# A change to a kernel

A Trainium2 kernel in Tile. Each change is traced through the code before it is run; then its result is given, and at the end why.

## The inputs

From the reference program:

~~~python
D_MODEL = 2048
BATCH = 1
SEQ = 256
DEPTH = 1
HEAD_DIM = 64
FOX_HEADS = D_MODEL // (2 * HEAD_DIM)
SWA_Q_HEADS = D_MODEL // (2 * HEAD_DIM)
SWA_KV_HEADS = SWA_Q_HEADS // 4
D_MIX = (FOX_HEADS + SWA_Q_HEADS) * HEAD_DIM
WINDOW = 128
SWA_BLOCK = WINDOW
Q_BLOCK = 128
D_FF = 5632
ROPE_THETA = 10000.0
EPS = 1e-6
SPLIT_SIZES = (
    FOX_HEADS * HEAD_DIM,
    FOX_HEADS * HEAD_DIM,
    FOX_HEADS * HEAD_DIM,
    FOX_HEADS,
    SWA_Q_HEADS * HEAD_DIM,
    SWA_KV_HEADS * HEAD_DIM,
    SWA_KV_HEADS * HEAD_DIM,
)
D_IN_PROJ = sum(SPLIT_SIZES)
SPLIT_POINTS = tuple(int(v) for v in np.cumsum(SPLIT_SIZES)[:-1])
kernel_name = "hybrid_fox_swa_sink_macaron"
_drawn_inputs = setup_inputs
def setup_inputs(seed: int = 0) -> dict:
    key = jax.random.key(seed)
    ks = jax.random.split(key, 24)
    f32 = jnp.float32
    def w(k, shape, fan_in):
        return jax.random.normal(k, shape, f32) * (fan_in ** -0.5)
    def gain(k, shape):
        return 1.0 + 0.02 * jax.random.normal(k, shape, f32)
    x = jax.random.normal(ks[0], (BATCH, SEQ, D_MODEL), f32)
    positions = jnp.broadcast_to(jnp.arange(SEQ, dtype=jnp.int32), (BATCH, SEQ))
    return {
        "x": x,
        "positions": positions,
        "norm_ffn1_g": gain(ks[1], (DEPTH, D_MODEL)),
        "ffn1_w_gate": w(ks[2], (DEPTH, D_MODEL, D_FF), D_MODEL),
        "ffn1_w_up": w(ks[3], (DEPTH, D_MODEL, D_FF), D_MODEL),
        "ffn1_w_down": w(ks[4], (DEPTH, D_FF, D_MODEL), D_FF),
        "norm_mix_g": gain(ks[5], (DEPTH, D_MODEL)),
        "w_in": w(ks[6], (DEPTH, D_MODEL, D_IN_PROJ), D_MODEL),
        "b_forget": 0.1 * jax.random.normal(ks[7], (DEPTH, FOX_HEADS), f32),
        "fox_q_norm_g": gain(ks[8], (DEPTH, HEAD_DIM)),
        "fox_k_norm_g": gain(ks[9], (DEPTH, HEAD_DIM)),
        "swa_q_norm_g": gain(ks[10], (DEPTH, HEAD_DIM)),
        "swa_k_norm_g": gain(ks[11], (DEPTH, HEAD_DIM)),
        "swa_sinks": 0.5 * jax.random.normal(ks[12], (DEPTH, SWA_Q_HEADS), f32),
        "out_norm_fox_g": gain(ks[13], (DEPTH, FOX_HEADS * HEAD_DIM)),
        "out_norm_swa_g": gain(ks[14], (DEPTH, SWA_Q_HEADS * HEAD_DIM)),
        "w_out": w(ks[15], (DEPTH, D_MIX, D_MODEL), D_MIX),
        "norm_ffn2_g": gain(ks[16], (DEPTH, D_MODEL)),
        "ffn2_w_gate": w(ks[17], (DEPTH, D_MODEL, D_FF), D_MODEL),
        "ffn2_w_up": w(ks[18], (DEPTH, D_MODEL, D_FF), D_MODEL),
        "ffn2_w_down": w(ks[19], (DEPTH, D_FF, D_MODEL), D_FF),
    }
def setup_inputs(seed=0):
    import zlib
    import numpy as np
    out = dict(_drawn_inputs(seed))
    spreads = {}
    factors = {'norm_ffn1_g': 5.153,
     'b_forget': 3.38,
     'fox_q_norm_g': 8.0,
     'fox_k_norm_g': 8.0,
     'swa_q_norm_g': 5.567,
     'swa_k_norm_g': 6.031,
     'swa_sinks': 41.767,
     'out_norm_fox_g': 112.254,
     'out_norm_swa_g': 117.55,
     'norm_ffn2_g': 29.043}
    for name, (base, spread) in spreads.items():
        noise = np.random.default_rng([zlib.crc32(name.encode()), seed]).standard_normal(out[name].shape)
        drawn = base * np.exp(spread * noise) if base else spread * noise
        out[name] = __import__('jax').numpy.asarray(drawn.astype(out[name].dtype))
    for name, factor in factors.items():
        out[name] = (out[name] * factor).astype(out[name].dtype)
    return out
~~~

## The kernel

This version passes the check below.

~~~python
from contextlib import ExitStack, nullcontext
import numpy as np
import concourse.bass as bass
import concourse.tile as tile
from concourse import mybir
from concourse._compat import with_exitstack
F32 = mybir.dt.float32
F32R = mybir.dt.float32r
I32 = mybir.dt.int32
BF16 = mybir.dt.bfloat16
AF = mybir.ActivationFunctionType
ALU = mybir.AluOpType
AX = mybir.AxisListType
P = 128
D = 2048
SEQ = 256
NT = SEQ // P
KD = D // P
FF = 5632
KF = FF // P
HD = 64
NH = 16
NKV = 4
EPS = 1e-6
WARM = 10
NSW = 16 + NH * HD + 2 * NKV * HD
SWC = NSW // 4
NEG = -3.0e38
REUSE = "tile"
MANUAL = {mybir.EngineType.DVE, mybir.EngineType.Activation, mybir.EngineType.SP}
NX = (2, 2, 2)
NB = FF // 512
UNITS = ["D" * 8, "DDSDSSDD"] + ["DSDSDSSD"] * (NB - 2)
FORMS = ((0, 1), (0, 2), (0, 3), (0, 4))
PLAN = [("U", 0)] + [x for b in range(1, NB) for x in (("U", b), ("D", (b - 1,)))][:-1] + [("D", (NB - 2, NB - 1))]
ADDER = "dve"
NSTAGE = 2
C_ID, C_ONE, C_TRI, C_MSK, C_INVF = 0, 128, 256, 384, 896
C_END = 928
V_G1, V_GM, V_G2, V_GF, V_GS = 0, 16, 32, 48, 56
V_BF, V_SINK, V_SQ, V_SK, V_FQ, V_FK = 64, 80, 96, 160, 224, 225
V_END = 226
TWO_PI = 2.0 * np.pi
INV_2PI = float(np.float32(1.0 / TWO_PI))
RND = 1.5 * 2.0**23
def _short(x, bits):
    m, e = np.frexp(x)
    return float(np.ldexp(np.round(np.ldexp(m, bits)), e - bits))
P1 = _short(TWO_PI, 12)
P2 = _short(TWO_PI - P1, 12)
P3 = float(np.float32(TWO_PI - P1 - P2))
def _residue(x):
    r = x - TWO_PI * np.round(x / TWO_PI)
    a = _short(r, 12)
    return a, float(np.float32(r - a))
Q1A, Q1B = _residue(2.0**9)
Q2A, Q2B = _residue(2.0**20)
@with_exitstack
def hybrid_layer(ctx: ExitStack, tc: tile.TileContext, a: dict, out: bass.AP):
    nc = tc.nc
    keep = ctx.enter_context(tc.tile_pool(name="keep", bufs=1))
    sp = ctx.enter_context(tc.tile_pool(name="sp", bufs=1))
    hold = ctx.enter_context(tc.tile_pool(name="hold", bufs=1))
    ring = ctx.enter_context(tc.tile_pool(name="ring", bufs=1))
    ps = ctx.enter_context(tc.tile_pool(name="ps", bufs=2, space=bass.MemoryType.PSUM))
    def keep_ring(name, dt):
        return [ring.tile([P, 2048], dt, name="%s%d" % (name, i)) for i in range(2)]
    def acc_pair():
        return [ps.tile([P, 512], F32, tag="acc", name="acc", bufs=6) for _ in range(NT)]
    def small_ps():
        return ps.tile([P, 512], F32, tag="sm", name="sm", bufs=2)
    def score_ps():
        return ps.tile([P, 512], F32, tag="acc", name="sc", bufs=6)
    SLOT = 2048
    rings = [keep_ring("raw", F32), keep_ring("whi", F32R), keep_ring("wlo", F32R)]
    extra = [[], [], []]
    turn = [0, 0, 0]
    def slot(i):
        slots = rings[i] + extra[i]
        turn[i] = (turn[i] + 1) % len(slots)
        return slots[turn[i]]
    half = [0]
    def weights(src):
        n = src.shape[1] // 2
        at = half[0] = (half[0] + 1) % 4
        raw, hi, lo = (r[at // 2][:, at % 2 * 1024 : at % 2 * 1024 + 1024] for r in rings)
        if n % 512:
            raw, hi, lo = (t.rearrange("p (k n) -> p k n", k=2)[:, :, :n] for t in (raw, hi, lo))
            src = src.rearrange("p (k n) -> p k n", k=2)
        nc.sync.dma_start(raw, src)
        parts(hi, lo, raw)
        return tuple(r[at // 2][:, at % 2 * 1024 : at % 2 * 1024 + 1024] for r in rings[1:])
    def parts(hi, lo, src):
        nc.scalar.copy(hi, src)
        nc.vector.tensor_tensor(out=lo, in0=src, in1=hi.bitcast(F32), op=ALU.subtract)
    def cols_of(t):
        return [t[:, i * 512 : i * 512 + 512] for i in range(t.shape[1] // 512)]
    def load(src, pieces=1):
        raw = slot(0)
        n = SLOT // pieces
        for i in range(pieces):
            nc.sync.dma_start(raw[:, i * n : i * n + n], src[:, i * n : i * n + n])
        return raw
    def prepare(kind, raw, pieces=1):
        hi, lo = slot(1), slot(2)
        if kind == "D":
            n = SLOT // pieces
            for i in range(pieces):
                m = slice(i * n, i * n + n)
                parts(hi[:, m], lo[:, m], raw[:, m])
            return list(zip(cols_of(hi), cols_of(lo)))
        sums, hs, ls = slot(0), slot(1), slot(2)
        tt = nc.vector.tensor_tensor
        nc.scalar.copy(hi[:, :1536], raw[:, :1536])
        tt(
            out=sums[:, :1024].rearrange("p (j n) -> p j n", j=2),
            in0=raw.rearrange("p (j n) -> p j n", j=4)[:, 0:3:2, :],
            in1=raw[:, 1536:2048].unsqueeze(1).broadcast_to([P, 2, 512]), op=ALU.add,
        )
        nc.scalar.copy(hs[:, :1024], sums[:, :1024])
        tt(out=sums[:, 1024:1536], in0=sums[:, 0:512], in1=raw[:, 1024:1536], op=ALU.add)
        tt(out=sums[:, 1536:2048], in0=sums[:, 1024:1536], in1=raw[:, 512:1024], op=ALU.add)
        nc.scalar.copy(hs[:, 1024:], sums[:, 1024:])
        tt(out=lo[:, :1536], in0=raw[:, :1536], in1=hi[:, :1536].bitcast(F32), op=ALU.subtract)
        tt(out=ls, in0=sums, in1=hs.bitcast(F32), op=ALU.subtract)
        return list(zip(cols_of(hi)[:3], cols_of(lo)[:3])) + list(zip(cols_of(hs), cols_of(ls)))
    def pipeline(steps):
        free, n = len(rings[1]) + len(extra[1]), 0
        turn[:] = [-1] * 3
        for step in [None] + steps:
            if step is not None:
                step["mm"](step["w"])
                free += step["need"]
                for f in step["after"]:
                    f()
            while n < len(steps) and steps[n]["need"] <= free:
                nxt = steps[n]
                nxt["w"] = nxt["prep"]()
                free -= nxt["need"]
                n += 1
            for f in step["late"] if step is not None else ():
                f()
    cst = keep.tile([P, C_END], F32, name="cst")
    vec = keep.tile([P, 256], F32, name="vec")
    pos = keep.tile([P, NT], I32, name="pos")
    hold.tile([P, 214], F32, name="pad")
    h = hold.tile([P, NT, D], F32, name="h")
    ident = cst[:, C_ID : C_ID + P]
    ones = cst[:, C_ONE : C_ONE + P]
    tri = cst[:, C_TRI : C_TRI + P]
    m_swa = cst[:, C_MSK : C_MSK + SEQ]
    m_fox = cst[:, C_MSK + SEQ : C_MSK + 2 * SEQ]
    m_caus = m_fox[:, P:SEQ]
    nc.scalar.dma_start(vec[:, :V_END], a["vec"])
    def half_u(i):
        return hold.tile([P, 8, 2, SEQ], F32R, tag="u%d" % i, name="u%d" % i, bufs=1)
    def new_u():
        halves = [half_u(0), half_u(1)]
        return lambda k: halves[k // 8][:, k % 8]
    def tiles_of(t):
        return lambda k: t[:, k]
    def mean_rsqrt(pool, ssq, n, width, tag):
        x = pool.tile([P, n], F32, tag=tag + "x", name=tag + "x")
        y = pool.tile([P, n], F32, tag=tag + "y", name=tag + "y")
        t = pool.tile([P, n], F32, tag=tag + "t", name=tag + "t")
        nc.vector.tensor_scalar(
            out=x, in0=ssq, scalar1=1.0 / width, scalar2=EPS, op0=ALU.mult, op1=ALU.add
        )
        nc.vector.tensor_scalar(
            out=t.bitcast(I32), in0=x.bitcast(I32), scalar1=1, scalar2=None,
            op0=ALU.logical_shift_right,
        )
        nc.vector.tensor_scalar(
            out=y.bitcast(I32), in0=t.bitcast(I32), scalar1=-1.0, scalar2=float(0x5F3759DF),
            op0=ALU.mult, op1=ALU.add,
        )
        for _ in range(3):
            nc.vector.tensor_tensor(out=t, in0=y, in1=y, op=ALU.mult)
            nc.vector.scalar_tensor_tensor(
                out=t, in0=t, scalar=-0.5, in1=x, op0=ALU.mult, op1=ALU.mult
            )
            nc.vector.scalar_tensor_tensor(
                out=y, in0=t, scalar=1.5, in1=y, op0=ALU.add, op1=ALU.mult
            )
        return y
    def split_scaled(dst, src, gain):
        nc.scalar.mul(dst[:, 0, :], src, gain)
        nc.vector.scalar_tensor_tensor(
            out=dst[:, 1, :], in0=src, scalar=gain, in1=dst[:, 0, :].bitcast(F32),
            op0=ALU.mult, op1=ALU.subtract,
        )
    def add_squares(ssq, src, first):
        if first:
            nc.scalar.activation(ssq, src, AF.Square)
            return
        sq = sp.tile([P, 2, SEQ], F32, tag="sqh", name="sqh", bufs=2)
        nc.scalar.activation(sq, src, AF.Square)
        nc.gpsimd.tensor_tensor(out=ssq, in0=ssq, in1=sq, op=ALU.add)
    def rstd_tokens(ssq, width, tag):
        pb = small_ps()
        for t in range(NT):
            for i in range(2):
                nc.tensor.matmul(
                    pb[:, t : t + 1], lhsT=ssq[:, i, t * P : (t + 1) * P], rhs=ones[:, 0:1],
                    start=(i == 0), stop=(i == 1),
                )
        return mean_rsqrt(sp, pb[:, :NT], NT, width, tag)
    def mm3(o, shi, slo, mhi, mlo, start, stop):
        nc.tensor.matmul(o, lhsT=shi, rhs=mhi, start=start, stop=False)
        nc.tensor.matmul(o, lhsT=shi, rhs=mlo, start=False, stop=False)
        nc.tensor.matmul(o, lhsT=slo, rhs=mhi, start=False, stop=stop)
    def token_major(acc, u, nk, src_w, width=512, then=()):
        for kg in range(nk // 2):
            with tc.high_priority():
                hi, lo = weights(src_w[kg])
            for k, t in [(k, t) for k in range(2) for t in range(NT)]:
                kk = kg * 2 + k
                m = slice(k * 512, k * 512 + width)
                ts_ = slice(t * P, (t + 1) * P)
                mm3(
                    acc[t][:, :width], u(kk)[:, 0, ts_], u(kk)[:, 1, ts_], hi[:, m], lo[:, m],
                    start=(kk == 0), stop=(kk == nk - 1),
                )
            if kg == 1:
                for f in then:
                    f()
    def into_rows(src, c, finish):
        for i in range(2):
            bt = small_ps()
            for j in range(2):
                for t in range(NT):
                    m = slice((2 * i + j) * P, (2 * i + j + 1) * P)
                    nc.tensor.transpose(bt[:, j * SEQ + t * P : j * SEQ + (t + 1) * P], src[:, t, m], ident)
            finish(4 * c + 2 * i, bt.rearrange("p (j t) -> p j t", j=2))
    def group(kind, p, st, form, R, Q, wts, first, last, edge):
        def stat(k, t):
            a = st(k)
            return a[:, 0, t * P : (t + 1) * P], a[:, 1, t * P : (t + 1) * P]
        k = 2 * p
        if kind == "D":
            order = [(i, t) for i in range(4) for t in range(NT)]
            if last:
                order.sort(key=lambda it: it[1])
            for i, t in order:
                j = i // 2
                kk = k + (0, 1, 1, 0)[i]
                mm3(
                    R[t][j], *stat(kk, t), *wts[i],
                    start=first and i % 2 == 0, stop=last and i % 2 == 1,
                )
            return
        fm = [(form[:, i, 0, :], form[:, i, 1, :]) for i in range(4)]
        for bank, sh, i, own in (
            (Q[0], stat(k, 0), 0, True), (R[0][0], stat(k + 1, 0), 1, False), (R[0][1], fm[0], 2, False),
            (Q[1], fm[3], 3, True), (Q[3], fm[2], 4, True), (Q[2], fm[1], 5, True),
            (R[1][0], stat(k + 1, 1), 6, False),
        ):
            mm3(bank, *sh, *wts[i], start=own and edge[0], stop=own and edge[1])
    def block(kinds, ids, st, forms, prep, after, R, Q):
        steps, count, ns = [], {"S": 0, "D": 0}, kinds.count("S")
        for n, kind in enumerate(kinds):
            p = ids[kind][count[kind]]
            count[kind] += 1
            def mm(wts, n=n, kind=kind, p=p, edge=(count["S"] == 1, count["S"] == ns)):
                if n == 0:
                    R.extend(acc_pair() for _ in range(NT))
                if kind == "S" and not Q:
                    Q.extend(acc_pair() + [small_ps(), small_ps()])
                group(kind, p, st, forms.get(p), R, Q, wts, n == 0, n == len(kinds) - 1, edge)
            then = list(after.get(n, ()))
            if kind == "S" and count["S"] == ns:
                then += after["sums"]
            if n == len(kinds) - 1:
                then += after["end"]
            steps.append({
                "late": after.get(("late", n), ()), "need": 2 if kind == "S" else 1, "mm": mm, "after": then,
                "prep": lambda kind=kind, p=p: prep(kind, p),
            })
        return steps
    def mix(r, x):
        a11, a12, a21, a22 = r[:, 0, :P], r[:, 1, :P], r[:, 0, P:], r[:, 1, P:]
        for o_, in0, in1 in (
            (x[:, 3], a21, a22), (x[:, 1], x[:, 3], a11), (x[:, 2], a11, a21),
        ):
            nc.vector.tensor_tensor(out=o_, in0=in0, in1=in1, op=ALU.subtract)
        nc.vector.tensor_tensor(out=x[:, 0], in0=x[:, 1], in1=a12, op=ALU.add)
    def mix_parts(x, ax):
        parts(ax[:, :, 0, :], ax[:, :, 1, :], x)
    def mix_tiles():
        return (
            sp.tile([P, 2, SEQ], F32, tag="sqh", name="r", bufs=2),
            sp.tile([P, 4, P], F32, tag="sqh", name="x", bufs=2),
        )
    def ffn(pool, u, rm, wgu, wd, first=None, done=None, out=None):
        fu = {p: pool.tile([P, 4, 2, P], F32R, name="fu%d" % p) for p in range(len(FORMS))}
        stt, tt = nc.vector.scalar_tensor_tensor, nc.vector.tensor_tensor
        steps, pend, rows, rms, held = [], [], {}, [rm], {}
        def flush():
            while pend:
                pend.pop(0)()
        def split_into(b):
            def f(k, v):
                if k == 0:
                    rows[b] = pool.tile([P, 4, 2, SEQ], F32R, tag="hT", name="hT", bufs=2)
                hs = rows[b][:, k : k + 2, :, :]
                nc.scalar.copy(hs[:, :, 0, :], v)
                tt(out=hs[:, :, 1, :], in0=v, in1=hs[:, :, 0, :].bitcast(F32), op=ALU.subtract)
            return f
        def sums_of(p):
            r, held[p] = mix_tiles()
            for j in range(2):
                v = u(2 * p + j)
                tt(out=r[:, j], in0=v[:, 0, :].bitcast(F32), in1=v[:, 1, :].bitcast(F32), op=ALU.add)
            mix(r, held[p])
        def unit(b):
            kinds = UNITS[b]
            ns = kinds.count("S")
            R, Q, got = [], [], {}
            def sums():
                s = got["s"] = pool.tile([P, NT, 512], F32, tag="s", name="s", bufs=1)
                x = sp.tile([P, 512], F32, tag="sqh", name="x", bufs=2)
                y = sp.tile([P, 512], F32, tag="sqh", name="y", bufs=2)
                got["up"] = (y, x)
                nc.scalar.copy(s[:, 0, :], Q[0])
                tt(out=x, in0=Q[2], in1=s[:, 0, :], op=ALU.add)
                tt(out=y, in0=Q[1], in1=x, op=ALU.subtract)
                tt(out=s[:, 1, :], in0=Q[3], in1=x, op=ALU.add)
                tt(out=x, in0=Q[1], in1=s[:, 1, :], op=ALU.subtract)
            def end():
                rm = rms[-1]
                if not got:
                    got["s"] = pool.tile([P, NT, 512], F32, tag="s", name="s", bufs=1)
                s = got["s"]
                up = got.get("up")
                for t in range(NT):
                    if up:
                        tt(out=s[:, t, :], in0=R[t][0], in1=s[:, t, :], op=ALU.add)
                    nc.scalar.activation(s[:, t, :], s[:, t, :] if up else R[t][0], AF.Silu, scale=rm[:, t : t + 1])
                    if up:
                        tt(out=up[t], in0=R[t][1], in1=up[t], op=ALU.add)
                for t in range(NT):
                    stt(
                        out=s[:, t, :], in0=up[t] if up else R[t][1], scalar=rm[:, t : t + 1], in1=s[:, t, :],
                        op0=ALU.mult, op1=ALU.mult,
                    )
                pend.append(lambda: into_rows(s, 0, split_into(b)))
            after = {1: [flush], "sums": [sums], "end": [end]}
            for p, (b_, n) in enumerate(FORMS):
                if b_ == b:
                    after.setdefault(n, []).append(lambda p=p: sums_of(p))
                    after.setdefault(("late", n), []).append(lambda p=p: mix_parts(held[p], fu[p]))
            prep = lambda kind, p: prepare(kind, load(wgu[b][p]))
            if b == 0 and first is not None:
                prep = first[0]
                for c in range(4):
                    after.setdefault(min(3 + c, 5), []).append(lambda c=c: first[1](c))
                after.setdefault(6, []).append(lambda: rms.append(first[2]()))
            return block(kinds, {"S": range(ns), "D": range(ns, 8)}, u, fu, prep, after, R, Q)
        def down(blocks, final):
            steps = []
            for cp in range(2):
                R = []
                def end(R=R, cp=cp):
                    c0 = 2 * cp * 512
                    for t in range(NT):
                        if ADDER == "dma" and not final:
                            st = pool.tile([P, 1024], F32, tag="st", name="st", bufs=NSTAGE)
                            for j in range(2):
                                nc.scalar.mul(st[:, j * 512 : j * 512 + 512], R[t][j], 0.5)
                            nc.gpsimd.dma_start(h[:, t, c0 : c0 + 1024], st, accum_op=ALU.add)
                            continue
                        for j in range(2):
                            last = out is not None and final and cp == 1 and (t, j) == (1, 1)
                            for a0, n in ((0, 256), (256, 256)) if last else ((0, 512),):
                                c = c0 + j * 512 + a0
                                o_ = h[:, t, c : c + n]
                                stt(out=o_, in0=R[t][j][:, a0 : a0 + n], scalar=0.5, in1=o_, op0=ALU.mult, op1=ALU.add)
                                if out is not None and final:
                                    q = nc.gpsimd if cp == 0 else nc.scalar if a0 else nc.sync
                                    q.dma_start(out[:, t, c : c + n], o_)
                    if final and done is not None:
                        pend.extend(f for j in range(2) for f in done(2 * cp + j))
                steps += block(
                    "D" * (2 * len(blocks)), {"D": range(2 * len(blocks))},
                    lambda k: rows[blocks[k // 4]][:, k % 4], {},
                    lambda kind, p, cp=cp: prepare(kind, load(wd[cp][2 * blocks[p // 2] + p % 2])),
                    {1: [flush], "end": [end]}, R, [],
                )
            return steps
        for n, (what, arg) in enumerate(PLAN):
            steps += unit(arg) if what == "U" else down(arg, n == len(PLAN) - 1)
        with tc.manual_schedule(engines=MANUAL) if MANUAL else nullcontext():
            pipeline(steps)
        return pend
    def residual(c, acc, scale):
        cs = slice(c * 512, (c + 1) * 512)
        for t in range(NT):
            sc = scale if isinstance(scale, float) else scale[:, t : t + 1]
            nc.vector.scalar_tensor_tensor(
                out=h[:, t, cs], in0=acc[t], scalar=sc, in1=h[:, t, cs], op0=ALU.mult, op1=ALU.add
            )
    def squares(ssq, c, pool=None):
        for t in range(NT):
            if pool is None:
                sq = sp.tile([P, 512], F32, tag="sqh", name="sqh", bufs=2)
            else:
                sq = pool.tile([P, NT, 512], F32, tag="s", name="sq", bufs=1)[:, 0]
            nc.scalar.activation(sq, h[:, t, c * 512 : (c + 1) * 512], AF.Square, accum_out=ssq[:, t, c : c + 1])
    def next_u(u, ssq, gcol, c):
        cs = slice(c * 512, (c + 1) * 512)
        squares(ssq, c)
        def finish(k, v):
            for j in range(2):
                split_scaled(u(k + j), v[:, j, :], vec[:, gcol + k + j : gcol + k + j + 1])
        return lambda: into_rows(h[:, :, cs], c, finish)
    def rstd_blocks(ssq, tag):
        tot = sp.tile([P, NT], F32, tag=tag + "s", name=tag + "s")
        nc.vector.tensor_reduce(out=tot, in_=ssq, axis=AX.X, op=ALU.add)
        return mean_rsqrt(sp, tot, NT, D, tag)
    u1 = new_u()
    with tc.tile_pool(name="f1", bufs=1) as fp:
        for i, (nm, dt) in enumerate((("rawx", F32), ("whix", F32R), ("wlox", F32R))):
            extra[i] = [fp.tile([P, 2048], dt, name=nm + str(j)) for j in range(NX[i])]
        xs = [fp.tile([P, 4, 2, SEQ], F32, tag="hT", name="xs%d" % i, bufs=2) for i in range(2)]
        zero = fp.tile([P, 512], BF16, tag="s", name="zero", bufs=1)
        nc.vector.memset(zero, 0.0)
        nc.scalar.mul(zero[:, 0:2], zero[:, 2:4], 1.0)
        warm = small_ps()
        for i in range(WARM):
            nc.tensor.matmul(warm, lhsT=zero[:, 0:P], rhs=zero, start=True, stop=True)
        def early(kind, p):
            xc = xs[p // 4][:, p % 4]
            nc.sync.dma_start(xc, a["xT"][p])
            for j in range(2):
                k = 2 * p + j
                split_scaled(u1(k), xc[:, j, :], vec[:, V_G1 + k : V_G1 + k + 1])
            w = prepare("D", load(a["wgu1"][0][p], (4, 2)[p] if p < 2 else 1), (4, 2)[p] if p < 2 else 1)
            if 3 <= p < 7:
                cs = slice((p - 3) * 512, (p - 2) * 512)
                nc.sync.dma_start(h[:, :, cs], a["x"].rearrange("t p d -> p t d")[:, :, cs])
            if p == 7:
                nc.sync.dma_start(cst, a["cst"])
                nc.sync.dma_start(pos, a["pos"])
            return w
        ss1 = sp.tile([P, NT, 4], F32, tag="ssb", name="ss1", bufs=2)
        um = new_u()
        ssm = sp.tile([P, NT, 4], F32, tag="ssb", name="ssm", bufs=2)
        then = ffn(
            fp, u1, None, a["wgu1"], a["wd1"], (early, lambda c: squares(ss1, c, fp), lambda: rstd_blocks(ss1, "rm")), lambda c: [next_u(um, ssm, V_GM, c)],
        )
    extra = [[], [], []]
    rm = rstd_blocks(ssm, "rm")
    with tc.tile_pool(name="mix", bufs=1) as mp:
        ap_ = mp
        n2 = NT * 32
        pf = ap_.tile([P, 32], F32, name="pf")[:, :NT]
        nc.vector.tensor_copy(pf, pos)
        ang = ap_.tile([P, NT, 32], F32, name="ang")
        invf = cst[:, C_INVF : C_INVF + 32]
        for t in range(NT):
            nc.vector.tensor_scalar_mul(ang[:, t, :], invf, pf[:, t : t + 1])
        ang = ang.rearrange("p t j -> p (t j)")
        part = ap_.tile([P, 3, n2], F32, tag="sq", name="part")
        cnt = ap_.tile([P, 2, n2], F32, tag="pr", name="cnt", bufs=2)
        tmp = ap_.tile([P, 3, n2], F32, tag="qp", name="tmp", bufs=2)
        def rounded(dst, src, magic, scale=1.0):
            nc.vector.tensor_scalar(out=dst, in0=src, scalar1=scale, scalar2=magic, op0=ALU.mult, op1=ALU.add)
            nc.vector.tensor_scalar(out=dst, in0=dst, scalar1=-magic, scalar2=None, op0=ALU.add)
        def reduced(x, k):
            rounded(k, x, RND, INV_2PI)
            for c in (P1, P2, P3):
                nc.vector.scalar_tensor_tensor(out=x, in0=k, scalar=-c, in1=x, op0=ALU.mult, op1=ALU.add)
        rounded(tmp[:, 0, :], ang, RND * 2.0**20)
        rounded(tmp[:, 1, :], ang, RND * 2.0**9)
        nc.vector.tensor_tensor(out=part[:, 0, :], in0=ang, in1=tmp[:, 1, :], op=ALU.subtract)
        nc.vector.tensor_tensor(out=tmp[:, 1, :], in0=tmp[:, 1, :], in1=tmp[:, 0, :], op=ALU.subtract)
        nc.vector.tensor_scalar_mul(cnt[:, 0, :], tmp[:, 1, :], 2.0**-9)
        nc.vector.tensor_scalar_mul(cnt[:, 1, :], tmp[:, 0, :], 2.0**-20)
        nc.vector.tensor_scalar_mul(part[:, 1, :], cnt[:, 0, :], Q1A)
        nc.vector.tensor_scalar_mul(part[:, 2, :], cnt[:, 1, :], Q2A)
        reduced(part, tmp)
        red = part[:, 0, :]
        for i in (1, 2):
            nc.vector.tensor_tensor(out=red, in0=red, in1=part[:, i, :], op=ALU.add)
        for i, q in ((0, Q1B), (1, Q2B)):
            nc.vector.scalar_tensor_tensor(
                out=red, in0=cnt[:, i, :], scalar=q, in1=red, op0=ALU.mult, op1=ALU.add
            )
        reduced(red, tmp[:, 0, :])
        pi_in = 3.1415925
        nc.vector.tensor_scalar(out=red, in0=red, scalar1=pi_in, scalar2=-pi_in, op0=ALU.min, op1=ALU.max)
        nc.vector.scalar_tensor_tensor(
            out=part[:, 1, :], in0=red, scalar=-1.0, in1=red, op0=ALU.mult, op1=ALU.max
        )
        nc.vector.tensor_scalar(
            out=part[:, 1, :], in0=part[:, 1, :], scalar1=-1.0, scalar2=float(np.pi / 2), op0=ALU.mult, op1=ALU.add
        )
        trig = ap_.tile([P, 2, NT, 32], F32, name="trig")
        nc.scalar.activation(trig.rearrange("p s t j -> p s (t j)"), part[:, 0:2, :], AF.Sin)
        sin_, cos_ = trig[:, 0], trig[:, 1]
        def rope_tables(name, gcol):
            g = vec[:, gcol : gcol + HD]
            ga = g[:, 0:32].unsqueeze(1).broadcast_to([P, NT, 32])
            gb = g[:, 32:64].unsqueeze(1).broadcast_to([P, NT, 32])
            tb = ap_.tile([P, 4, NT, 32], F32, name=name)
            for i, (x, y) in enumerate(((cos_, ga), (sin_, gb), (cos_, gb), (sin_, ga))):
                nc.vector.tensor_tensor(out=tb[:, i], in0=x, in1=y, op=ALU.mult)
            return tb
        tq = rope_tables("tq", V_SQ)
        tk = rope_tables("tk", V_SK)
        nsink = ap_.tile([P, 32], F32, name="nsink")[:, :NH]
        nc.vector.tensor_scalar_mul(nsink, vec[:, V_SINK : V_SINK + NH], -1.0)
        def softmax_pv(scores, mask, vals, dst, nsk=None, paired=False):
            s0 = ap_.tile([P, 4, P], F32, tag="s0", name="s0", bufs=2)
            s1_ = ap_.tile([P, 4, SEQ], F32, tag="s1", name="s1", bufs=2)
            if paired:
                bs = [score_ps() for _ in range(2)]
                for g in range(2):
                    for b in range(2):
                        scores(2 * b + g, 0, bs[b][:, g * P : (g + 1) * P])
                for b in range(2):
                    nc.vector.tensor_tensor(
                        out=s0[:, 2 * b : 2 * b + 2, :], in0=bs[b][:, : 2 * P].rearrange("p (j k) -> p j k", j=2),
                        in1=m_caus.unsqueeze(1).broadcast_to([P, 2, P]), op=ALU.add,
                    )
                bs = [score_ps() for _ in range(2)]
                for g in range(2):
                    for b in range(2):
                        scores(2 * b + g, 1, bs[b][:, g * SEQ : (g + 1) * SEQ])
            else:
                b0 = score_ps()
                for j in range(4):
                    scores(j, 0, b0[:, j * P : (j + 1) * P])
                nc.vector.tensor_tensor(
                    out=s0, in0=b0.rearrange("p (j k) -> p j k", j=4),
                    in1=m_caus.unsqueeze(1).broadcast_to([P, 4, P]), op=ALU.add,
                )
            for jj in range(2):
                if paired:
                    b1 = bs[jj]
                else:
                    b1 = score_ps()
                    for j in range(2):
                        scores(2 * jj + j, 1, b1[:, j * SEQ : (j + 1) * SEQ])
                nc.vector.tensor_tensor(
                    out=s1_[:, 2 * jj : 2 * jj + 2, :], in0=b1.rearrange("p (j k) -> p j k", j=2),
                    in1=mask.unsqueeze(1).broadcast_to([P, 2, SEQ]), op=ALU.add,
                )
            nm = ap_.tile([P, 2, 4], F32, tag="nm", name="nm", bufs=3)
            for i, s in ((0, s0), (1, s1_)):
                nc.vector.tensor_reduce(out=nm[:, i, :], in_=s, axis=AX.X, op=ALU.max, negate=True)
            den = ap_.tile([P, 2, 4], F32, tag="den", name="den", bufs=3)
            if nsk is not None:
                nb = nsk.unsqueeze(1).broadcast_to([P, 2, 2, 2])
                by4 = lambda x: x.rearrange("p i (b g) -> p i b g", b=2)
                nc.vector.tensor_tensor(out=by4(nm), in0=by4(nm), in1=nb, op=ALU.min)
            for i, s in ((0, s0), (1, s1_)):
                for j in range(4):
                    nc.scalar.activation(
                        s[:, j, :], s[:, j, :], AF.Exp, bias=nm[:, i, j : j + 1],
                        accum_out=den[:, i, j : j + 1],
                    )
            if nsk is not None:
                es = ap_.tile([P, 2, 4], F32, tag="es", name="es", bufs=3)
                nc.vector.tensor_tensor(out=by4(es), in0=by4(nm), in1=nb, op=ALU.subtract)
                nc.scalar.activation(es, es, AF.Exp)
                nc.vector.tensor_tensor(out=den, in0=den, in1=es, op=ALU.add)
            rd = ap_.tile([P, 2, 4], F32, tag="rd", name="rd", bufs=3)
            nc.vector.reciprocal(rd, den)
            for i, s in ((0, s0), (1, s1_)):
                for j in range(4):
                    nc.vector.tensor_scalar_mul(s[:, j, :], s[:, j, :], rd[:, i, j : j + 1])
            p0 = ap_.tile([P, 4, SEQ], F32, tag="p0", name="p0", bufs=1)
            p1 = ap_.tile([P, 4, P], F32, tag="p1", name="p1", bufs=1)
            for to, src in (
                (p0[:, :, 0:P], s0), (p0[:, :, P:SEQ], s1_[:, :, 0:P]), (p1, s1_[:, :, P:SEQ]),
            ):
                bt = small_ps()
                for j in range(4):
                    nc.tensor.transpose(bt[:, j * P : (j + 1) * P], src[:, j, :], ident)
                nc.scalar.copy(to, bt.rearrange("p (j k) -> p j k", j=4))
            bo = small_ps()
            for j in range(4):
                rows = slice(j % 2 * HD, j % 2 * HD + HD)
                c0 = j // 2 * SEQ
                nc.tensor.matmul(bo[rows, c0 : c0 + SEQ], lhsT=vals(0, j), rhs=p0[:, j, :], start=True, stop=False)
                nc.tensor.matmul(bo[rows, c0 + P : c0 + SEQ], lhsT=vals(1, j), rhs=p1[:, j, :], start=False, stop=True)
            nc.scalar.copy(dst, bo.rearrange("p (a t) -> p a t", a=2))
        prs = ap_.tile([P, NT, NSW], F32, tag="prs", name="prs")
        for c in range(4):
            acc = acc_pair()
            token_major(acc, um, KD, a["ws"][c], SWC, then=then)
            then = []
            for t in range(NT):
                nc.scalar.mul(prs[:, t, c * SWC : (c + 1) * SWC], acc[t][:, :SWC], rm[:, t : t + 1])
        def fox_mm(hf, i):
            acc = acc_pair()
            token_major(acc, um, KD, a["wf"][hf, i])
            return acc
        accq = fox_mm(0, 0)
        z = ap_.tile([P, NT, NH], F32, name="z")
        za = ap_.tile([P, NT, NH], F32, name="za")
        nc.vector.tensor_tensor(
            out=z, in0=prs[:, :, 0:NH], in1=vec[:, V_BF : V_BF + NH].unsqueeze(1).broadcast_to([P, NT, NH]), op=ALU.add
        )
        nc.vector.scalar_tensor_tensor(out=za, in0=z, scalar=-1.0, in1=z, op0=ALU.mult, op1=ALU.min)
        nc.scalar.activation(za, za, AF.Exp)
        nc.vector.tensor_scalar_add(za, za, 1.0)
        nc.scalar.activation(za, za, AF.Ln)
        nc.vector.scalar_tensor_tensor(out=z, in0=z, scalar=0.0, in1=za, op0=ALU.min, op1=ALU.subtract)
        cf = ap_.tile([P, NT, NH], F32, name="cf")
        pc = small_ps()
        nc.tensor.matmul(pc[:, 0:NH], lhsT=tri, rhs=z[:, 0, :], start=True, stop=True)
        nc.tensor.matmul(pc[:, NH : 2 * NH], lhsT=ones, rhs=z[:, 0, :], start=True, stop=False)
        nc.tensor.matmul(pc[:, NH : 2 * NH], lhsT=tri, rhs=z[:, 1, :], start=False, stop=True)
        nc.vector.tensor_copy(cf.rearrange("p t j -> p (t j)"), pc[:, 0 : 2 * NH])
        nqk = NH + NKV
        ssw = ap_.tile([P, NT, nqk], F32, name="ssw")
        for t in range(NT):
            for aa in range(2):
                n = nqk // 2
                sq = ap_.tile([P, n * HD], F32, tag="sq", name="sq")
                nc.scalar.activation(sq, prs[:, t, NH + aa * n * HD : NH + (aa + 1) * n * HD], AF.Square)
                nc.vector.tensor_reduce(
                    out=ssw[:, t, aa * n : (aa + 1) * n], in_=sq.rearrange("p (j e) -> p j e", e=HD),
                    axis=AX.X, op=ALU.add,
                )
        rw = mean_rsqrt(ap_, ssw.rearrange("p t j -> p (t j)"), NT * nqk, HD, "rw")
        rw = rw.rearrange("p (t j) -> p t j", t=NT)
        nc.vector.tensor_scalar_mul(rw[:, :, 0:NH], rw[:, :, 0:NH], HD**-0.5)
        ap_.tile([P, 96], F32, name="mpad")
        def unit_tile(shape, dt, name):
            return ap_.tile(shape, dt, tag="aT", name=name, bufs=3)
        qk = [unit_tile([P, 5, SEQ], F32, "qk%d" % aa) for aa in range(2)]
        for t in range(NT):
            qr = ap_.tile([P, nqk, HD], F32, tag="pr", name="qr", bufs=2)
            tr = ap_.tile([P, NH, 32], F32, tag="sq", name="tr")
            pq = prs[:, t, NH : NH + nqk * HD].rearrange("p (j e) -> p j e", e=HD)
            for j0, nj, tb in ((0, NH, tq), (NH, NKV, tk)):
                js = slice(j0, j0 + nj)
                x1, x2 = pq[:, js, 0:32], pq[:, js, 32:64]
                tab = [tb[:, i, t].unsqueeze(1).broadcast_to([P, nj, 32]) for i in range(4)]
                for es_, xa, ta, xb, tb_, op in (
                    (slice(0, 32), x1, tab[0], x2, tab[1], ALU.subtract),
                    (slice(32, 64), x2, tab[2], x1, tab[3], ALU.add),
                ):
                    o_ = qr[:, js, es_]
                    w_ = tr[:, 0:nj, :]
                    nc.vector.tensor_tensor(out=o_, in0=xa, in1=ta, op=ALU.mult)
                    nc.vector.tensor_tensor(out=w_, in0=xb, in1=tb_, op=ALU.mult)
                    nc.vector.tensor_tensor(out=o_, in0=o_, in1=w_, op=op)
            rb_ = rw[:, t, :].unsqueeze(2).broadcast_to([P, nqk, HD])
            ts_ = slice(t * P, (t + 1) * P)
            for aa in range(2):
                qp = ap_.tile([P, 5, P], F32, tag="qp", name="qp", bufs=2)
                for dst, j0, n in ((qp[:, 0:4, :], aa * 8, 8), (qp[:, 4:5, :], NH + 2 * aa, 2)):
                    nc.vector.tensor_tensor(
                        out=dst.rearrange("p g (b e) -> p b g e", b=2),
                        in0=qr[:, j0 : j0 + n, :].rearrange("p (b g) e -> p b g e", b=2),
                        in1=rb_[:, j0 : j0 + n, :].rearrange("p (b g) e -> p b g e", b=2), op=ALU.mult,
                    )
                bt, bk = small_ps(), small_ps()
                for g in range(5):
                    o_ = bt[:, g * P : (g + 1) * P] if g < 4 else bk[:, 0:P]
                    nc.tensor.transpose(o_, qp[:, g, :], ident)
                nc.scalar.copy(qk[aa][:, 0:4, ts_], bt.rearrange("p (g k) -> p g k", g=4))
                nc.vector.tensor_copy(qk[aa][:, 4, ts_], bk[:, 0:P])
        osw = ap_.tile([P, 8, SEQ], F32, name="osw")
        sss = ap_.tile([P, 2, SEQ], F32, name="sss")
        v0 = NH + nqk * HD
        def window_unit(n):
            aa, i = n // 2, n % 2
            def sc(j, blk, o_):
                rows = slice(j // 2 * HD, j // 2 * HD + HD)
                nk = SEQ if blk else P
                nc.tensor.matmul(
                    o_, lhsT=qk[aa][rows, 2 * i + j % 2, blk * P : (blk + 1) * P], rhs=qk[aa][rows, 4, 0:nk],
                    start=True, stop=True,
                )
            def val(kb, j):
                c0 = v0 + (2 * aa + j // 2) * HD
                return prs[:, kb, c0 : c0 + HD]
            dst = osw[:, 4 * aa + i : 4 * aa + i + 3 : 2, :]
            nsk = nsink.rearrange("p (k g) -> p k g", g=4)[:, 2 * aa : 2 * aa + 2, 2 * i : 2 * i + 2]
            softmax_pv(sc, m_swa, val, dst, nsk, paired=True)
            add_squares(sss, dst, n == 0)
        ofx = ap_.tile([P, 8, SEQ], F32, name="ofx")
        ssx = ap_.tile([P, 2, SEQ], F32, name="ssx")
        aug = {}
        def fox_evac(i, acc):
            pr = ap_.tile([P, NT, 512], F32, tag="pr", name="pr", bufs=2)
            ssf = ap_.tile([P, NT, 8], F32, tag="ssf", name="ssf", bufs=2)
            for t in range(NT):
                nc.scalar.mul(pr[:, t, :], acc[t], rm[:, t : t + 1])
                sq = ap_.tile([P, 512], F32, tag="sq", name="sq")
                nc.scalar.activation(sq, pr[:, t, :], AF.Square)
                nc.vector.tensor_reduce(
                    out=ssf[:, t, :], in_=sq.rearrange("p (j e) -> p j e", e=HD), axis=AX.X, op=ALU.add
                )
            rf = mean_rsqrt(ap_, ssf.rearrange("p t j -> p (t j)"), NT * 8, HD, "rf")
            if i == 0:
                nc.vector.tensor_scalar_mul(rf, rf, HD**-0.5)
            return pr, rf.rearrange("p (t j) -> p t j", t=NT)
        def fox_rows(hf, i, pr, rf):
            gcol = (V_FQ, V_FK)[i]
            if i == 0:
                aug[hf] = [unit_tile([HD + 2, 2, 4, SEQ], F32, "aug%d" % jj) for jj in range(2)]
            for t in range(NT):
                qa = ap_.tile([P, 8, HD + 2], F32, tag="qp", name="qa", bufs=2)
                nc.vector.tensor_tensor(
                    out=qa[:, :, 0:HD], in0=pr[:, t, :].rearrange("p (j e) -> p j e", e=HD),
                    in1=rf[:, t, :].unsqueeze(2).broadcast_to([P, 8, HD]), op=ALU.mult,
                )
                nc.gpsimd.memset(qa[:, :, HD + 1 - i : HD + 2 - i], -1.0 if i == 0 else 1.0)
                nc.vector.tensor_copy(
                    qa[:, :, HD + i : HD + i + 1].rearrange("p j o -> p (j o)"),
                    cf[:, t, hf * 8 : hf * 8 + 8],
                )
                for jj in range(2):
                    bt = small_ps()
                    for j in range(4):
                        nc.tensor.transpose(
                            bt[0 : HD + 2, j * P : (j + 1) * P], qa[:, jj * 4 + j, :], ident
                        )
                    scaled = nc.vector.tensor_scalar_mul if jj else nc.scalar.mul
                    scaled(
                        aug[hf][jj][:, i, :, t * P : (t + 1) * P],
                        bt[0 : HD + 2, :].rearrange("p (j k) -> p j k", j=4),
                        vec[0 : HD + 2, gcol : gcol + 1],
                    )
        def fox_v(hf, acc):
            for t in range(NT):
                nc.scalar.mul(vf[:, hf, t, :], acc[t], rm[:, t : t + 1])
        def fox_unit(hf, jj):
            k0 = hf * 4 + jj * 2
            qk_ = aug[hf][jj]
            def sc(j, blk, o_):
                nk = SEQ if blk else P
                nc.tensor.matmul(
                    o_, lhsT=qk_[:, 0, j, blk * P : (blk + 1) * P], rhs=qk_[:, 1, j, 0:nk], start=True, stop=True
                )
            softmax_pv(
                sc, m_fox,
                lambda kb, j: vf[:, hf, kb, (jj * 4 + j) * HD : (jj * 4 + j + 1) * HD],
                ofx[:, k0 : k0 + 2, :],
            )
            add_squares(ssx, ofx[:, k0 : k0 + 2, :], k0 == 0)
        q0 = fox_evac(0, accq)
        acck = fox_mm(0, 1)
        window_unit(0)
        window_unit(1)
        fox_rows(0, 0, *q0)
        fox_rows(0, 1, *fox_evac(1, acck))
        accv = fox_mm(0, 2)
        window_unit(2)
        window_unit(3)
        rs = rstd_tokens(sss, NH * HD, "rs")
        vf = ap_.tile([P, 2, NT, 512], F32, tag="prs", name="vf")
        fox_v(0, accv)
        def gained(dst, src, gcol):
            for k in range(8):
                split_scaled(dst(k), src[:, k, :], vec[:, gcol + k : gcol + k + 1])
        def project(half, c, oT, r, then=()):
            acc = acc_pair()
            token_major(acc, oT, 8, a["wo"][half, c], then=then)
            residual(c, acc, r)
        accq = fox_mm(1, 0)
        fox_unit(0, 0)
        q1 = fox_evac(0, accq)
        acck = fox_mm(1, 1)
        fox_unit(0, 1)
        fox_rows(1, 0, *q1)
        k1 = fox_evac(1, acck)
        accv = fox_mm(1, 2)
        oTs = tiles_of(half_u(0))
        gained(oTs, osw, V_GS)
        fox_rows(1, 1, *k1)
        fox_v(1, accv)
        project(1, 0, oTs, rs)
        fox_unit(1, 0)
        project(1, 1, oTs, rs)
        fox_unit(1, 1)
        project(1, 2, oTs, rs)
        quarters = [unit_tile([P, 4, 2, SEQ], F32R, "oTf%d" % i) for i in range(2)]
        def oTf(k):
            return quarters[k // 4][:, k % 4]
        gained(oTf, ofx, V_GF)
        rx = rstd_tokens(ssx, NH * HD, "rx")
        project(1, 3, oTs, rs)
        u2 = new_u()
        ss2 = sp.tile([P, NT, 4], F32, tag="ssb", name="ss2", bufs=2)
        then = []
        for c in range(D // 512):
            project(0, c, oTf, rx, then)
            then = [next_u(u2, ss2, V_G2, c)]
        for f in then:
            f()
    rm2 = rstd_blocks(ss2, "rm")
    with tc.tile_pool(name="f2", bufs=1, reuse_waits=REUSE) as fp:
        for i, (nm, dt) in enumerate((("rawy", F32), ("whiy", F32R), ("wloy", F32R))):
            extra[i] = [fp.tile([P, 2048], dt, name=nm + str(j)) for j in range(NX[i])]
        ffn(fp, u2, rm2, a["wgu2"], a["wd2"], out=out.rearrange("(t p) d -> p t d", p=P))
def _arrays(x, positions, norm_ffn1_g, ffn1_w_gate, ffn1_w_up, ffn1_w_down, norm_mix_g, w_in, b_forget,
            fox_q_norm_g, fox_k_norm_g, swa_q_norm_g, swa_k_norm_g, swa_sinks, out_norm_fox_g, out_norm_swa_g,
            w_out, norm_ffn2_g, ffn2_w_gate, ffn2_w_up, ffn2_w_down):
    f32 = np.float32
    d = {}
    def blocks(w, rows, cols):
        n, m = w.shape
        w = w.reshape(n // P // rows, rows, P, m // cols, cols).transpose(3, 0, 2, 1, 4)
        return w.reshape(m // cols, n // P // rows, P, rows * cols)
    def cols(w):
        return blocks(w, 2, 512)
    def twos(w0, w1):
        x = np.stack([cols(w0).reshape(-1, w0.shape[0] // (2 * P), P, 2, 512), cols(w1).reshape(-1, w1.shape[0] // (2 * P), P, 2, 512)])
        x = np.stack([x[0, ..., 0, :], x[0, ..., 1, :], x[1, ..., 1, :], x[1, ..., 0, :]], -2)
        return x.reshape(*x.shape[:-2], 2048)
    def by_two(w):
        v = w.reshape(w.shape[0], -1, 2, 512)
        return twos(v[:, :, 0].reshape(w.shape[0], -1), v[:, :, 1].reshape(w.shape[0], -1))
    d["wgu1"], d["wd1"] = twos(ffn1_w_gate[0], ffn1_w_up[0]), by_two(ffn1_w_down[0])
    d["wgu2"], d["wd2"] = twos(ffn2_w_gate[0], ffn2_w_up[0]), by_two(ffn2_w_down[0])
    w = w_in[0]
    nf = NH * HD
    d["ws"] = blocks(w[:, 3 * nf :], 2, SWC)
    d["wf"] = np.stack([blocks(w[:, i * nf : (i + 1) * nf], 2, 512) for i in range(3)], 1)
    d["wo"] = np.stack([cols(w_out[0][:nf]), cols(w_out[0][nf:])])
    d["xT"] = x[0].T.reshape(KD // 2, 2, P, SEQ).transpose(0, 2, 1, 3)
    d["x"] = x[0].reshape(NT, P, D)
    d["pos"] = positions[0].reshape(NT, P).T
    vec = np.zeros((P, V_END), f32)
    for col, g in (
        (V_G1, norm_ffn1_g), (V_GM, norm_mix_g), (V_G2, norm_ffn2_g), (V_GF, out_norm_fox_g), (V_GS, out_norm_swa_g),
    ):
        n = g.shape[1] // P
        vec[:, col : col + n] = g[0].reshape(n, P).T
    vec[:, V_BF : V_BF + NH] = b_forget[0]
    vec[:, V_SINK : V_SINK + NH] = swa_sinks[0]
    vec[:, V_SQ : V_SQ + HD] = swa_q_norm_g[0]
    vec[:, V_SK : V_SK + HD] = swa_k_norm_g[0]
    vec[:HD, V_FQ] = fox_q_norm_g[0]
    vec[:HD, V_FK] = fox_k_norm_g[0]
    vec[HD : HD + 2, V_FQ : V_FK + 1] = 1.0
    d["vec"] = vec
    cst = np.zeros((P, C_END), f32)
    i, j = np.arange(P)[:, None], np.arange(P)[None, :]
    cst[:, C_ID : C_ID + P] = i == j
    cst[:, C_ONE : C_ONE + P] = 1.0
    cst[:, C_TRI : C_TRI + P] = i <= j
    cst[:, C_MSK : C_MSK + P] = np.where(j > i, 0.0, NEG)
    for m in (C_MSK + P, C_MSK + 3 * P):
        cst[:, m : m + P] = np.where(j <= i, 0.0, NEG)
    cst[:, C_INVF : C_INVF + 32] = (10000.0 ** (-np.arange(0, HD, 2, dtype=np.float64) / HD)).astype(f32)
    d["cst"] = cst
    return {k: np.ascontiguousarray(v) for k, v in d.items()}
def kernel(**inputs):
    import concourse.bacc as bacc
    from concourse.bass_utils import run_bass_kernel_spmd
    arrays = _arrays(**{k: np.asarray(v) for k, v in inputs.items()})
    nc = bacc.Bacc("TRN2", target_bir_lowering=False, num_devices=1)
    aps = {
        k: nc.dram_tensor("in_" + k, v.shape, mybir.dt.from_np(v.dtype), kind="ExternalInput").ap()
        for k, v in arrays.items()
    }
    out = nc.dram_tensor("out_0", (SEQ, D), F32, kind="ExternalOutput").ap()
    with tile.TileContext(nc, schedule_with_timeline_sim=True) as tc:
        hybrid_layer(tc, aps, out)
    r = run_bass_kernel_spmd(nc, [{"in_" + k: v for k, v in arrays.items()}], core_ids=[0])
    return r.results[0]["out_0"].reshape(1, SEQ, D)
~~~

## The check

Each version is built for the chip and then run in the instruction-level simulator with its race detector on. The run must end, and the outputs must be finite and agree with the reference within bounds. A version can fail by a data race, a semaphore race, a deadlock, NaN or inf, wrong values, a read of memory that it has not written, or a refusal by the build. The simulator fills memory that was never written with NaN and refuses most reads of bytes that still belong to an earlier tile. Tile gives a tile its slot at its first write; tiles of one tag take their slots in the order in which the code first writes them, while other ready work may be reordered; a deadlock over slots is found when the kernel is built. The race detector takes semaphore waits and drains, with what follows from them, as order. Queue order serves between TensorE's matmuls and transposes, except in the row-tile case below; on another engine it does not order a compute instruction's write after an earlier compute instruction's read, whatever the distance. It also counts as data races, when nothing orders them, two engines on one PSUM bank and 32-partition quadrant, reads included; two matmuls from different row tiles of one tiling mode into one bank and quadrant; and two Pool instructions in which different Q7 cores both read or both write the same 16 partitions, the cores being counted from each operand's start partition. A wait on an engine's compute instruction covers its earlier compute instructions. Most reads of SBUF or PSUM bytes last written under another tensor's name are refused, padding included.

## Change 1, to the kernel above

~~~diff
--- before.py
+++ after.py
@@ -30,11 +30,11 @@
 MANUAL = {mybir.EngineType.DVE, mybir.EngineType.Activation, mybir.EngineType.SP}
 NX = (2, 2, 2)
 NB = FF // 512
-UNITS = ["D" * 8, "DDSDSSDD"] + ["DSDSDSSD"] * (NB - 2)
-FORMS = ((0, 1), (0, 2), (0, 3), (0, 4))
+UNITS = ["D" * 8, "DDSSDSDD"] + ["SDSSDSDS"] * (NB - 2)
+FORMS = ((0, 1), (0, 2), (0, 3), (0, 4), (0, 5))
 PLAN = [("U", 0)] + [x for b in range(1, NB) for x in (("U", b), ("D", (b - 1,)))][:-1] + [("D", (NB - 2, NB - 1))]
-ADDER = "dve"
-NSTAGE = 2
+ADDER = "dma"
+NSTAGE = 3
 C_ID, C_ONE, C_TRI, C_MSK, C_INVF = 0, 128, 256, 384, 896
 C_END = 928
 V_G1, V_GM, V_G2, V_GF, V_GS = 0, 16, 32, 48, 56
@@ -232,32 +232,34 @@
                     m = slice((2 * i + j) * P, (2 * i + j + 1) * P)
                     nc.tensor.transpose(bt[:, j * SEQ + t * P : j * SEQ + (t + 1) * P], src[:, t, m], ident)
             finish(4 * c + 2 * i, bt.rearrange("p (j t) -> p j t", j=2))
-    def group(kind, p, st, form, R, Q, wts, first, last, edge):
+    def group(kind, p, st, form, R, Q, wts, begun, edge, left):
         def stat(k, t):
             a = st(k)
             return a[:, 0, t * P : (t + 1) * P], a[:, 1, t * P : (t + 1) * P]
+        def into(t, j, sh, w, stop):
+            mm3(R[t][j], *sh, *w, start=(t, j) not in begun, stop=stop)
+            begun.add((t, j))
         k = 2 * p
         if kind == "D":
             order = [(i, t) for i in range(4) for t in range(NT)]
-            if last:
+            if not left:
                 order.sort(key=lambda it: it[1])
             for i, t in order:
-                j = i // 2
                 kk = k + (0, 1, 1, 0)[i]
-                mm3(
-                    R[t][j], *stat(kk, t), *wts[i],
-                    start=first and i % 2 == 0, stop=last and i % 2 == 1,
-                )
+                done = "D" not in left and i % 2 == 1
+                into(t, i // 2, stat(kk, t), wts[i], done and (not left or t + i // 2 == 2))
             return
         fm = [(form[:, i, 0, :], form[:, i, 1, :]) for i in range(4)]
-        for bank, sh, i, own in (
-            (Q[0], stat(k, 0), 0, True), (R[0][0], stat(k + 1, 0), 1, False), (R[0][1], fm[0], 2, False),
-            (Q[1], fm[3], 3, True), (Q[3], fm[2], 4, True), (Q[2], fm[1], 5, True),
-            (R[1][0], stat(k + 1, 1), 6, False),
+        for to, sh, i in (
+            (0, stat(k, 0), 0), ((0, 0), stat(k + 1, 0), 1), ((0, 1), fm[0], 2),
+            (1, fm[3], 3), (3, fm[2], 4), (2, fm[1], 5), ((1, 0), stat(k + 1, 1), 6),
         ):
-            mm3(bank, *sh, *wts[i], start=own and edge[0], stop=own and edge[1])
+            if isinstance(to, tuple):
+                into(*to, sh, wts[i], not left)
+            else:
+                mm3(Q[to], *sh, *wts[i], start=edge[0], stop=edge[1])
     def block(kinds, ids, st, forms, prep, after, R, Q):
-        steps, count, ns = [], {"S": 0, "D": 0}, kinds.count("S")
+        steps, count, ns, begun = [], {"S": 0, "D": 0}, kinds.count("S"), set()
         for n, kind in enumerate(kinds):
             p = ids[kind][count[kind]]
             count[kind] += 1
@@ -266,7 +268,7 @@
                     R.extend(acc_pair() for _ in range(NT))
                 if kind == "S" and not Q:
                     Q.extend(acc_pair() + [small_ps(), small_ps()])
-                group(kind, p, st, forms.get(p), R, Q, wts, n == 0, n == len(kinds) - 1, edge)
+                group(kind, p, st, forms.get(p), R, Q, wts, begun, edge, kinds[n + 1 :])
             then = list(after.get(n, ()))
             if kind == "S" and count["S"] == ns:
                 then += after["sums"]
~~~

### Trace

1. The hunks, in order.
- Constants: `UNITS` now holds "DDSSDSDD" and "SDSSDSDS". `FORMS` gains `(0, 5)`, which adds one `fu4` tile. `ADDER = "dma"` and `NSTAGE = 3` turn on tag `st` ([P, 1024] F32, 3 slots) and the accumulating Pool DMA into `h`.
- `group`: takes `begun`, `edge` and `left`. It alters the start and stop flags on banks R and Q.
- `block`: makes a `begun` set per call and passes `kinds[n + 1 :]`.

2. Counts. "DDSSDSDD" has S at n = 2, 3, 5, so ns = 3, S uses p = 0..2 and D uses p = 3..7. "SDSSDSDS" has S at 0, 2, 3, 5, 7, so ns = 5, S uses p = 0..4 and D uses p = 5..7. Does every S have a form? `fu = {p: ... for p in range(len(FORMS))}` gives p = 0..4, and `forms.get(4)` is a tile. `wgu[b][p]` has the same packing for every p. This closes.

3. Is `fu4` written before it is read? It comes from unit 0 at n = 5: `sums_of(4)` reads u(8) and u(9). In the first FFN `early` at p = 4 writes them, and that prep precedes the mm of step 4, hence n = 5. `mix_parts(held[4], fu[4])` follows as a late call of step 5. The first reader is unit 2 at n = 7. Between the after and the late call, the preps and `squares(ss1, c, fp)` take no `sqh` slot (the latter uses tag `s`), so `r` and `x` fill the two slots as for the other p. This closes.

4. Start flags. Unit 2, n = 0 is an S: `into` starts (0,0), (0,1), (1,0) because `begun` is empty, and Q starts with edge[0] true. At n = 1 (D) only (1,1) is absent from `begun`: order i = 0, 1 hits j = 0 without a start, and i = 2, t = 1 starts (1,1). A middle trip, n = 3, starts nothing. In a leading D, i = 0 starts (t,0) and i = 2 starts (t,1). Each tile is a full 2 KiB bank, so one start clears only its own group. `begun` is created once per `block` call, and `down` calls `block` once per cp with a fresh R.

5. Stop flags. At n = 6 (D) `left` is "S", so `done` holds for odd i and the stop needs `t + i // 2 == 2`, which is only t = 1, i = 3: bank (1,1), its last write. At n = 7 (S) `left` is "" and (0,0), (0,1), (1,0) stop, while Q stops by edge[1]. In "DDSSDSDD" the last D has `left` "" and stops all four. At n = 6 of that unit "D" is still in `left`, so nothing stops early. Each group gets one start and one stop, on its first and last write.

6. Could an S at n = 0 lock the PSUM slots? The first writes in tag acc are Q0, R00, R01, Q1, R10, then R11 at n = 1: six tiles on six slots. The preceding `down` block holds four, released by its `end`, which runs as an `after` of its last step, before the next preps and the next mm. ACT and DVE are manually ordered, and those reads precede anything that depends on the new unit.

7. Tag sm has two slots, and Q[3] and Q[2] hold both from n = 0 until `sums` at n = 7. Does `flush` at n = 1 then want a third? Per `PLAN`, each unit from 2 on follows a D block whose own n = 1 flush emptied `pend`. `down` refills it only when `final`. So `flush` at n = 1 of such a unit is empty. Unit 1 follows unit 0 directly, but its n = 0 and 1 are D: its flush takes and returns both slots before Q at n = 2. Unit 10 is flushed in the final D block at n = 1, before the first use of rows[10] at n = 2. This closes.

8. At n = 7 `then` is sums, then end. `s`, `x` and `y` are written by `sums` and read by `end`. The `s` slot (one buffer) was last read by transposes emitted in the earlier flush. The two DVE/ACT users of R touch separate banks, as the names R[t][0] and R[t][1] show.

9. Ring slots: `free` starts at 4, S takes 2 and D 1. The adjacent "SS" takes 4, and each mm gives its share back before the next prep. Unit 9's closing S and the following D take slots in the same cyclic order for all three rings, since each kind advances all three by its need. A prep is held back only until earlier steps are emitted, so no cycle forms.

10. The DMA adder. ACT writes `st` from R[t][j], which is PSUM to SBUF in F32 and legal for ACT. Pool then issues `h[:, t, c0 : c0 + 1024] += st`. The Trainium skill's DMA page ties per-element accumulate to SWDGE, which GpSimd is; no cast and no repeated destination element occur, and both ends are SBUF. Its 1024 elements per row stay below the 2048 CCE limit.

11. Is the accumulate ordered? The same page warns that an accumulate beside another access of the same bytes loses a write unless the earlier DMA's semaphore is awaited. Block b writes the same four (t, c0) regions as block b-1, so each DMA is write-after-write (and a read) on `h`. Tile records access history on `h` and emits the waits across its DMA processors. The earlier `squares` reads in unit 0 and the sync loads of `h` are ordered by the same history. Final `stt` on DVE reads `h` after the DMAs through RAW. `st` slot reuse by ACT waits on the DMA that read it. Whether the builder drops a wait for two DMAs on one software queue is not printed; nothing in the printed lines calls for that.

12. Space in bytes at f1.
- keep: 3712 + 1024 + 32 = 4768.
- sp: 4096 + 64 + ten small 32s = 4480.
- hold: 864 + 16384 + 32768 = 50016.
- ring: 49152.
- f1: 49152 extra, 16384 hT, 4096 s, 20480 fu, 12288 st = 102400.

The sum is 210816. The limit is about 208 KiB (224 - 16), leaving about 2,000. f2 is the same. The mix pool is unchanged at about 99008. This fits, narrowly, if the usable size is the full 208 KiB.

13. Values. The S kind now covers five of eight pairs. The Q combinations in `sums` are linear in p, so accumulating more p under one start and stop is exact algebra. The rounding is fp32-like through the hi/lo split. The DMA sum is 0.5·R added in F32, the same total as the `stt`.

14. Weighing. No certain fault emerged. The riskiest access is the accumulating DMA onto `h`, closed by Tile's dependency tracking on `h[:, t, c0 : c0 + 1024]`; after it comes the margin of about 2,000 bytes. The flags close by `(t, j) not in begun` and `t + i // 2 == 2`. The forecast is a pass.

Verdict before the run: it passes the check (chance of passing: 82 in 100).

### Result

The version passed the check. It also gave the right result on a Trainium2 chip.

## Why change 1 passed

A near version read memory that it had not written, or went out of bounds:

~~~text
RuntimeError: Attempt to read data for psum tensor acc_909 (id: 26) accessed memory that's potentially conflicting with
  - acc_765 (line 69, id: 19)
~~~

From that version to this one:

~~~diff
--- before.py
+++ after.py
@@ -233,30 +233,32 @@
                     nc.tensor.transpose(bt[:, j * SEQ + t * P : j * SEQ + (t + 1) * P], src[:, t, m], ident)
             finish(4 * c + 2 * i, bt.rearrange("p (j t) -> p j t", j=2))
-    def group(kind, p, st, form, R, Q, wts, first, last, edge):
+    def group(kind, p, st, form, R, Q, wts, begun, edge, left):
         def stat(k, t):
             a = st(k)
             return a[:, 0, t * P : (t + 1) * P], a[:, 1, t * P : (t + 1) * P]
+        def into(t, j, sh, w, stop):
+            mm3(R[t][j], *sh, *w, start=(t, j) not in begun, stop=stop)
+            begun.add((t, j))
         k = 2 * p
         if kind == "D":
             order = [(i, t) for i in range(4) for t in range(NT)]
-            if last:
+            if not left:
                 order.sort(key=lambda it: it[1])
             for i, t in order:
-                j = i // 2
                 kk = k + (0, 1, 1, 0)[i]
-                mm3(
-                    R[t][j], *stat(kk, t), *wts[i],
-                    start=first and i % 2 == 0, stop=last and i % 2 == 1,
-                )
+                done = "D" not in left and i % 2 == 1
+                into(t, i // 2, stat(kk, t), wts[i], done and (not left or t + i // 2 == 2))
             return
         fm = [(form[:, i, 0, :], form[:, i, 1, :]) for i in range(4)]
-        for bank, sh, i, own in (
-            (Q[0], stat(k, 0), 0, True), (R[0][0], stat(k + 1, 0), 1, False), (R[0][1], fm[0], 2, False),
-            (Q[1], fm[3], 3, True), (Q[3], fm[2], 4, True), (Q[2], fm[1], 5, True),
-            (R[1][0], stat(k + 1, 1), 6, False),
+        for to, sh, i in (
+            (0, stat(k, 0), 0), ((0, 0), stat(k + 1, 0), 1), ((0, 1), fm[0], 2),
+            (1, fm[3], 3), (3, fm[2], 4), (2, fm[1], 5), ((1, 0), stat(k + 1, 1), 6),
         ):
-            mm3(bank, *sh, *wts[i], start=own and edge[0], stop=own and edge[1])
+            if isinstance(to, tuple):
+                into(*to, sh, wts[i], not left)
+            else:
+                mm3(Q[to], *sh, *wts[i], start=edge[0], stop=edge[1])
     def block(kinds, ids, st, forms, prep, after, R, Q):
-        steps, count, ns = [], {"S": 0, "D": 0}, kinds.count("S")
+        steps, count, ns, begun = [], {"S": 0, "D": 0}, kinds.count("S"), set()
         for n, kind in enumerate(kinds):
             p = ids[kind][count[kind]]
@@ -267,5 +269,5 @@
                 if kind == "S" and not Q:
                     Q.extend(acc_pair() + [small_ps(), small_ps()])
-                group(kind, p, st, forms.get(p), R, Q, wts, n == 0, n == len(kinds) - 1, edge)
+                group(kind, p, st, forms.get(p), R, Q, wts, begun, edge, kinds[n + 1 :])
             then = list(after.get(n, ()))
             if kind == "S" and count["S"] == ns:
~~~

A unit of "SDSSDSDS" opens with an S group, so the easiest thing to break is the first write to its R banks. Such a group writes R[0][0], R[0][1] and R[1][0], and R[1][1] is first met by the D group at n = 1. The line that keeps it right is `mm3(R[t][j], *sh, *w, start=(t, j) not in begun, stop=stop)`, with `begun` a fresh set per `block` call: each bank starts once, at its own first write.

The near version has `start=first and i % 2 == 0` in the D branch, and in the S branch `start=own and edge[0]` with `own` False for the R entries. With S at n = 0, no R bank ever starts. The matmul then accumulates, which reads bytes that still belong to the slot's earlier tile. The message says so: a read for acc_909 meets acc_765. That acc_909 is one of these R tiles is likely, not named.

The rule is the message's refusal of stale bytes; the Trainium skill's PSUM page agrees that the first matmul of a group that has its bank to itself, with no memset to 0 before it, must carry the start flag. The kernel before the change was protected because each of its units began with D.

At the other end, `not left` and `t + i // 2 == 2` place the stops when S comes last. The chip run also gave the right result.

The trace in hindsight. The forecast was right. Step 4 decided it, with (0,0), (0,1), (1,0) started at n = 0 and (1,1) at n = 1; step 5 does the same for the stops. Step 8 is false in "The two DVE/ACT users of R touch separate banks": in a unit with S, `end` reads R[t][0] and R[t][1] both through `tt`, on DVE, and ACT reads only `s`; among the units, ACT reads R[t][0] only in unit 0. Step 1 is false where it says that `group` alters the flags on bank Q: `own` was True for every Q entry, so these flags were `edge[0]` and `edge[1]` before and still are; only the flags on R change. The sums of step 12 recount to 210816 and 99008. Step 11 left open whether the builder drops a wait between accumulating DMAs, and step 12 whether about 2,000 bytes of margin suffice; for this build the pass shows that these DMAs are ordered and that the margin suffices.

To carry over. When the order of group kinds that share PSUM accumulators changes, check for every bank that its first matmul carries start and its last carries stop, above all where a flag is tied to one kind or to the first and last step.
